# A change to a kernel

A Trainium2 kernel in raw Bass. Each change is traced through the code before it is run; then its result is given, and at the end why.

## The inputs

From the reference program:

~~~python
D_MODEL = 1024
BATCH = 1
SEQ = 256
DEPTH = 2
N_EVEN = (DEPTH + 1) // 2
N_ODD = DEPTH // 2
D_HYENA = D_MODEL // 2
HYENA_ORDER = 2
SHORT_CONV = 3
FILTER_EMB = 33
FILTER_ORDER = 64
DECAY_FAST_PCT = 0.3
DECAY_SLOW_PCT = 1.5
DECAY_TARGET = 1e-2
HEAD_DIM = 64
N_Q_HEADS = (D_MODEL - D_HYENA) // HEAD_DIM
N_KV_HEADS = 2
WINDOW = 128
BLOCK = 128
D_IN0 = (HYENA_ORDER + 1) * D_HYENA + (N_Q_HEADS + 2 * N_KV_HEADS) * HEAD_DIM
RWKV_HEAD = 64
RWKV_HEADS = D_MODEL // RWKV_HEAD
LORA_W = 64
LORA_A = 64
LORA_G = 160
GN_EPS = 64e-5
D_FF = 2816
NORM_EPS = 1e-6
kernel_name = 'hybrid_hyena_swa_rwkv7_macaron_encoder'
~~~

The reference program's inputs, by name, type and shape:

~~~text
x: float32 [1, 256, 1024]
ffn1_norm: float32 [2, 1024]
ffn1_wg: float32 [2, 1024, 2816]
ffn1_wu: float32 [2, 1024, 2816]
ffn1_wd: float32 [2, 2816, 1024]
mix_norm: float32 [2, 1024]
ffn2_norm: float32 [2, 1024]
ffn2_wg: float32 [2, 1024, 2816]
ffn2_wu: float32 [2, 1024, 2816]
ffn2_wd: float32 [2, 2816, 1024]
ab_w_in: float32 [1, 1024, 2304]
ab_conv_w: float32 [1, 3, 1536]
ab_conv_b: float32 [1, 1536]
hy_f1_w: float32 [1, 33, 64]
hy_f1_b: float32 [1, 64]
hy_f2_w: float32 [1, 64, 64]
hy_f2_b: float32 [1, 64]
hy_f3_w: float32 [1, 64, 64]
hy_f3_b: float32 [1, 64]
hy_f4_w: float32 [1, 64, 1024]
hy_sin_freq: float32 [1, 64]
hy_bias: float32 [1, 512]
attn_q_norm: float32 [1, 64]
attn_k_norm: float32 [1, 64]
attn_sink: float32 [1, 8]
ab_w_out: float32 [1, 1024, 1024]
rw_mu: float32 [1, 6, 1024]
rw_w_r: float32 [1, 1024, 1024]
rw_w_k: float32 [1, 1024, 1024]
rw_w_v: float32 [1, 1024, 1024]
rw_w_o: float32 [1, 1024, 1024]
rw_w0: float32 [1, 2, 1024]
rw_w1: float32 [1, 2, 1024, 64]
rw_w2: float32 [1, 2, 64, 1024]
rw_a0: float32 [1, 2, 1024]
rw_a1: float32 [1, 2, 1024, 64]
rw_a2: float32 [1, 2, 64, 1024]
rw_g1: float32 [1, 1024, 160]
rw_g2: float32 [1, 160, 1024]
rw_k_k: float32 [1, 1024]
rw_k_a: float32 [1, 1024]
rw_r_k: float32 [1, 16, 64]
rw_ln_w: float32 [1, 1024]
rw_ln_b: float32 [1, 1024]
~~~

## The kernel

This version passes the check below. Parts that the changes do not touch are left out, as marked.

~~~python
import math
from contextlib import ExitStack
import numpy as np
import concourse.bass as bass
from concourse import mybir
P = 128
C = 1024
L = 256
CT = C // P
F = 2816
FT = F // P
HT = 4
NQ, NKV, HD = 8, 2, 64
LORA_G = 160
CH = 64
NCH = L // CH
NU = 2 * NCH
# ... lines 18 to 20 left out
FFN_STEPS = FT + 1
# ... lines 22 to 34 left out
OUT_AT = [(0, 0), (0, 1), (0, 2), (1, 0), (1, 1), (2, 0), (2, 1), (2, 2)]
O_AT = [(0, 2), (1, 0), (1, 1), (1, 2), (2, 0), (2, 1), (3, 0), (3, 1)]
def blocks_in(s):
    for s0 in S_FFN:
        if s in (s0, s0 + 1, s0 + FT):
# ... lines 40 to 52 left out
_cn = [("ones", P), ("ident", P), ("istack", CH), ("blockones", P), ("sel", CT * 16), ("selt", CT * P), ("perm", P),
       ("first", 2 * CH), ("first_incl", 2 * P), ("strict_incl", 2 * P), ("level", len(LEVELS) * CH), ("tri", len(LEVELS) * CH), ("reset", L)]
# ... lines 55 to 69 left out
def build(nc, io):
# ... lines 71 to 77 left out
    with ctx:
# ... lines 79 to 122 left out
        par_full, feat_full, x_full, ones_full, fw_full, win_full, dft_full, rest_full = (
            sem(f"{n}_full") for n in "par feat x ones fw win dft rest".split())
# ... lines 125 to 141 left out
        def split_hi(act, s, slot=None, uses=None, whole=True):
# ... lines 143 to 152 left out
        def split_lo(dve, s, slot=None):
            slot = s % 2 if slot is None else slot
            cut, _ = parts(s)
            dve.wait_ge(hi_ready, s + 1)
            nc.vector.tensor_tensor(WL[:, slot, :cut], raw[:, slot, :cut],
                                    WH[:, slot, :cut].bitcast(fp32), ALU.subtract).then_inc(lo_ready, 1)
        def split_last(pool, s, slot=None, eng=None, order=False):
# ... lines 160 to 166 left out
        def pool_ffn(pool, s0):
            p0 = s0 % 2
# ... lines 169 to 175 left out
            with pool.Fori(0, (FT - 4) // 2) as i:
                for u in range(2):
                    split_last(pool, s0 + 2 * i + (4 + u), slot=(p0 + u) % 2)
            split_last(pool, s0 + FT)
        def next_hi(act, s):
            if s < STEPS:
                split_hi(act, s)
        def next_lo(dve, s):
            if s < STEPS:
                split_lo(dve, s)
# ... lines 186 to 190 left out
        def three(out_ap, lo_off, slot, xh, xl, start, stop, rows=slice(0, P), m=P, **kw):
# ... lines 192 to 196 left out
        def project(out_ap, slot, b, inp=None, wait=None):
# ... lines 198 to 214 left out
        def pe_down(pe, slot, b, par_, first, last=False):
# ... lines 216 to 263 left out
        def pe_ffn(pe, n, s0, q0):
            p0 = s0 % 2
# ... lines 266 to 269 left out
            def step(f, o, first=False):
                s, slot = s0 + f, (p0 + o) % 2
# ... lines 272 to 282 left out
            step(2, 0, first=True)
            with pe.Fori(0, (FT - 4) // 2) as i:
                for u in range(2):
                    step(2 * i + (3 + u), (1 + u) % 2)
            step(FT - 1, (FT - 1) % 2)
            pe.wait_ge(lo_ready, s0 + FT + 1)
            pe.wait_ge(pl_ready, q0 + FT - 1)
            pe_down(pe, (s0 + FT) % 2, 0, FT % 2, False)
            pe.wait_ge(lo_last, s0 + FT + 1)
            pe.wait_ge(pl_ready, q0 + FT)
            pe_down(pe, (s0 + FT) % 2, 1, (FT - 1) % 2, False, last=True)
# ... lines 294 to 318 left out
        def dve_norm_in(dve, n, gain, residual=None, weights=None):
# ... lines 320 to 326 left out
            if weights is not None:
                next_lo(dve, weights)
# ... lines 329 to 347 left out
            nc.scalar.activation(std[:, :], stats_bank(n)[:, 0:L], ACT.Sqrt, bias=eps6[:, 0:1], scale=1.0 / C).then_inc(std_ready, 1)
        def dve_root(dve, n):
            dve.wait_ge(std_ready, n + 1)
            nc.vector.reciprocal(rstd[:, :], std[:, :]).then_inc(rstd_ready, 1)
        def act_ffn(act, n, s0, q0):
            p0 = s0 % 2
            next_hi(act, s0 + 1)
            if n:
                act_squares(act)
            def copy(f, o):
                act.wait_ge(blocks_done, 3 * s0 + 3 * f + 2)
                nc.scalar.activation(gus[o], gu_bank[:, o, :, L:2 * L], ACT.Copy).then_inc(gx_ready, 1)
            def rest(f, o):
                act.wait_ge(gs_ready, q0 + f + 1)
                nc.scalar.activation(sg[:, o, :], gus[o][:, 0, :], ACT.Silu).then_inc(sg_ready, 1)
                act.wait_ge(prod_ready, q0 + f + 1)
                act.wait_ge(blocks_done, 3 * s0 + 3 * f + 3)
                nc.scalar.activation(PH[:, o, :], prod[:, o, :], ACT.Copy).then_inc(ph_ready, 1)
            def glue(f, o):
                copy(f, o)
                rest(f, o)
            if n:
                copy(0, 0)
                next_hi(act, s0 + 2)
            else:
                act_filter_sin(act, 2)
                copy(0, 0)
                act_sqrt_table(act)
            act_root(act, n)
            nc.scalar.activation(small[:, 62:63], eps6[:, 0:1], ACT.Silu)
            if n == 0:
                next_hi(act, s0 + 2)
                act_filter_abs(act)
            if n == 0:
                rest(0, 0)
# ... lines 383 to 402 stand in the diff
        def dve_ffn(dve, n, s0, q0, own):
            p0 = s0 % 2
            next_lo(dve, s0 + 1)
            if n:
                split_last(dve, s0 + 1, eng=nc.vector, order=True)
            dve_sums(dve, own, n)
            both = rstd[:, :].rearrange("p (o t) -> p o t", o=1).broadcast_to([P, 2, L])
            def sums(f, o):
                dve.wait_ge(gx_ready, q0 + f + 1)
                nc.vector.tensor_tensor(gus[o], gu_bank[:, o, :, 0:L], gus[o], ALU.add).then_inc(gsum_ready, 1)
            def rest(f, o):
                if isinstance(f, int) and f == 0:
                    dve.wait_ge(rstd_ready, n + 1)
                dve.wait_ge(gsum_ready, q0 + f + 1)
                nc.vector.tensor_tensor(gus[o], gus[o], both, ALU.mult).then_inc(gs_ready, 1)
                dve.wait_ge(sg_ready, q0 + f + 1)
                dve.wait_ge(gs_ready, q0 + f + 1)
                nc.vector.tensor_tensor(prod[:, o, :], sg[:, o, :], gus[o][:, 1, :], ALU.mult).then_inc(prod_ready, 1)
                dve.wait_ge(ph_ready, q0 + f + 1)
                nc.vector.tensor_tensor(PL[:, o, :], prod[:, o, :], PH[:, o, :].bitcast(fp32), ALU.subtract)\
                    .then_inc(pl_ready, 1)
            def glue(f, o):
                sums(f, o)
                rest(f, o)
            sums(0, 0)
            if n == 0:
                dve_filter_window(dve, Own(dve, flt_own), n)
                next_lo(dve, s0 + 2)
                dve_filter_max(dve)
            else:
                next_lo(dve, s0 + 2)
                split_last(dve, s0 + 2, eng=nc.vector)
                dve_root(dve, n)
            rest(0, 0)
            if n == 0:
# ... lines 438 to 453 stand in the diff
        def bank_done(dve, s, n, j):
            if j == 0:
                dve.wait_ge(down_first, n + 1)
            else:
                dve.wait_ge(blocks_done, 3 * s + j)
        def dve_residual(dve, s, n, j):
            bank_done(dve, s, n, j)
            nc.vector.scalar_tensor_tensor(
                out=X[:, 2 * j:2 * j + 2, :], in0=DN[j][:, :].rearrange("p (a n) -> p a n", a=2), scalar=0.5,
                in1=X[:, 2 * j:2 * j + 2, :], op0=ALU.mult, op1=ALU.add).then_inc(x_ready, 1)
        eps6 = sb("eps6", [P, 4])
        NORM_TILES = [0, CT, 2 * CT, 3 * CT, None, 4 * CT]
        arena_offset = -(-nc.sbuf_base // 32) * 32
        arena = sb("arena", [P, ARENA])
        at = [0]
        def place(n):
            at[0] += n
            assert at[0] <= ARENA
            return arena[:, at[0] - n:at[0]]
        hcst = place(NHC)
        fw = place(NFW)
        HRI = place(4 * 512).rearrange("p (i k c) -> p i k c", i=2, k=2)
        TM = XSQ[:, :, :].rearrange("p k t -> p (k t)").rearrange("p (i c) -> p i c", i=4)
        U3 = place(4 * (L + 2)).rearrange("p (m t) -> p m t", t=L + 2)
        UQ = place(6 * L).rearrange("p (m t) -> p m t", t=L)
        UC = place(12 * L).rearrange("p (m t) -> p m t", t=L)
        YRI = [a[:, n:n + 4, :].rearrange("p m t -> p (m t)").rearrange("p (k c) -> p k c", k=2) for a, n in ((UQ, 0), (UC, 4))]
        ZT = place(2 * 512).rearrange("p (a c) -> p a c", a=2)
        QN = place(4 * L).rearrange("p (m t) -> p m t", t=L)
        KN = place(2 * L).rearrange("p (m t) -> p m t", t=L)
        PT = place(2 * 512).rearrange("p (o b q) -> p o b q", o=2, b=2)
        place(-(arena_offset // 4 + at[0]) % 8)
        hx2 = nc.alloc_sbuf_tensor_at("hx2", [P, HT, 2, L], f32r, offset=arena_offset + 4 * at[0])
        place(HT * 2 * L)
        AH, AL = hx2[:, :, 0, :], hx2[:, :, 1, :]
# ... lines 489 to 663 left out
        def pe_mix0(pe):
# ... lines 665 to 781 left out
            def out(k, m):
                b = (0 if k >= HT else 4) + m // 2
                xh, xl = (AH[:, k - HT, :], AL[:, k - HT, :]) if k >= HT else (HH[:, k, :], HL[:, k, :])
                step, at = OUT_AT[b]
                return three(half(OUTB[m // 2], m), at * BLK + (m % 2 * HT + k % HT) * P, (S_OUT + step) % 2, xh, xl,
# ... lines 787 to 825 left out
        def act_mix0(act):
            A = nc.scalar.activation
            act_squares(act)
            next_hi(act, S_IN + 1)
# ... lines 830 to 849 left out
            for j in range(18):
# ... lines 851 to 869 left out
                if j and j % 3 == 0:
                    next_hi(act, S_IN + j // 3 + 1)
# ... lines 872 to 880 left out
            next_hi(act, S_OUT + 1)
            next_hi(act, S_OUT + 2)
# ... lines 883 to 891 left out
        def dve_mix0(dve, own):
            tt, stt, ts = nc.vector.tensor_tensor, nc.vector.scalar_tensor_tensor, nc.vector.tensor_scalar
            split_last(dve, S_IN, eng=nc.vector, order=True)
            dve_sums(dve, own, 1)
            next_lo(dve, S_IN + 1)
# ... lines 897 to 903 left out
            def evacuate(j):
# ... lines 905 to 908 left out
                tt(u_home(j), u_home(j) if j < 3 else ub(j), rstd[:, :], ALU.mult).then_inc(u_ready, 1)
# ... lines 910 to 921 left out
            def norm():
                dve.wait_ge(bc_done, 1)
                for j in range(5):
# ... lines 925 to 927 left out
                    else:
                        own(ts(UQ[:, j, :], UQ[:, j, :], pcol("k_gain"), HD ** -0.5, ALU.mult, ALU.mult))
                        own.settle()
                        tt(KN[:, 0, :], UQ[:, j, :], half(BCAST[j], j), ALU.mult).then_inc(qn_ready, 1)
# ... lines 932 to 942 left out
            def shares(h):
                o = h % 2
                dve.wait_ge(ex_ready, h + 1)
                own(tt(aden, asum, aes, ALU.add))
# ... lines 947 to 952 left out
            def values(t):
                dve.wait_ge(mix_hh, t + 1)
                tt(AL[:, t, :], bank[2][:, 0:L], AH[:, t, :].bitcast(fp32), ALU.subtract).then_inc(mix_hl, 1)
            def times_filter(k):
                dve.wait_ge(zf_done, k + 1)
                for n in range(4):
                    i, o = ((0, 0), (1, 1), (0, 1), (1, 0))[n]
                    own(tt(TM[:, n, :], HRI[:, i, k, :], SPEC[k][o][:, :], ALU.mult))
                own.settle()
                own(tt(YRI[0][:, k, :], TM[:, 0, :], TM[:, 1, :], ALU.subtract))
                ins = tt(YRI[1][:, k, :], TM[:, 2, :], TM[:, 3, :], ALU.add)
# ... lines 964 to 968 left out
            for j in range(18):
# ... lines 970 to 981 left out
                if j > 1 and j % 3 == 1:
                    next_lo(dve, S_IN + j // 3 + 1)
# ... lines 984 to 991 left out
            next_lo(dve, S_OUT + 1)
            next_lo(dve, S_OUT + 2)
            for c in range(HT):
# ... lines 995 to 1002 left out
                tt(y, y, UC[:, c, :], ALU.mult).then_inc(ym_ready, 1)
# ... lines 1004 to 1036 left out
        def per_unit(n=NU, w=CH, pools=None):
            return splace(n * w, pools).rearrange("p (u s) -> p u s", s=w)
        def pair(n=NU, w=CH):
            return [per_unit(n, w), per_unit(n, w, fixed)]
        CE = splace(2 * L, front)
        AR = [per_unit(NU, 2 * CH, pools).rearrange("p u (i t) -> p u i t", i=2) for pools in (front, fixed)]
        BQ = pair(NU, 2 * CH)
        AQ, KTK, BTK = pair(), pair(), pair()
        VTK = pair(NCH)
        QF = per_unit(pools=fixed)
# ... lines 1047 to 1050 left out
        SQ, VQ, SW, WQ = (splace(NCH * CH, odd[1:2]).rearrange("p (c s) -> p c s", c=NCH) for _ in range(4))
        GM = splace(NCH * CH, odd[2:]).rearrange("p (c s) -> p c s", c=NCH)
        zpools = [[scan3, 4 * L, 0]] + odd + fixed
        XL = [splace(NCH * CH, odd[2:] if n < 3 else odd[1:2]).rearrange("p (c s) -> p c s", c=NCH)
              for n in range(len(LEVELS))]
        ZB = splace(NCH * CH, zpools).rearrange("p (c s) -> p c s", c=NCH)
# ... lines 1057 to 1064 left out
        blockones, istack = ccols("blockones", P), ccols("istack", CH)
        def mask64(name, off):
            return ccols(name, CH, off).rearrange("p (o s) -> p o s", o=1).broadcast_to([P, NCH, CH])
        def mask(name, z):
            return ccols(name, P, z * P).rearrange("p (o s) -> p o s", o=1).broadcast_to([P, NCH, P])
        def by_unit(a):
            return a.rearrange("p (u t) -> p u t", t=CH)
# ... lines 1072 to 1082 left out
        ka_ready, c_ready, e_ready = sem("ka_ready"), sem("c_ready"), sem("e_ready")
        tm_ready, rb_ready, bo_done, bo_read = sem("tm_ready"), sem("rb_ready"), sem("bo_done"), sem("bo_read")
        kd_ready, al_ready, be_ready, vc_ready = sem("kd_ready"), sem("al_ready"), sem("be_ready"), sem("vc_ready")
        tr_done, tr_ready, a_done, a_ready = sem("tr_done"), sem("tr_ready"), sem("a_done"), sem("a_ready")
        aq_done, aq_read, bq_done, abd_ready = sem("aq_done"), sem("aq_read"), sem("bq_done"), sem("abd_ready")
        xl_ready, z_done, zb_ready, d_done, t_ready, v_ready, w_ready, gm_ready = (
            sem(n) for n in "xl_ready z_done zb_ready d_done t_ready v_ready w_ready gm_ready".split())
        qf_ready = sem("qf_ready")
        r_done, r_ready, uu_done, uu_ready, y_done, s_done, s_ready = (
            sem(n) for n in "r_done r_ready uu_done uu_ready y_done s_done s_ready".split())
# ... lines 1093 to 1109 left out
        def pe_row_block(pe, slot, b, outs, i, k, wait=None):
# ... lines 1111 to 1142 left out
        def pe_mix1(pe):
# ... lines 1144 to 1179 left out
            for i in range(NCH):
                pe_r_whole(pe, CT - 1, 1, i)
# ... lines 1182 to 1184 left out
                pe_s(pe, CT - 1, 1, i)
                pe_y(pe, CT - 1, 1, i)
# ... lines 1187 to 1201 left out
        def at64(n, w=CH):
# ... lines 1203 to 1206 left out
        def pe_tr_wait(pe, t, n):
            if n:
                pe.wait_ge(tr_ready, 3 * t + n)
            else:
                pe.wait_ge(a_ready, 2 * t + 2)
                pe.wait_ge(vc_ready, t + 1)
        def pe_tr(pe, p, n, cs):
            src = (VC, by_unit(KD[p]), by_unit(BB[p]))[n]
            for c in cs:
                last = heads(bank[7], at64(c), src[:, c], istack)
            return last
        def pe_r_wait(pe, t, i):
# ... lines 1219 to 1221 left out
            else:
                pe.wait_ge(tr_ready, 3 * t + 3)
                pe.wait_ge(t_ready, 6 * t + 6)
                pe.wait_ge(a_ready, 2 * t + 2)
        def pe_r(pe, p, i, z, value):
            u = units(i)[z]
            if value:
                return heads(bank[4], at64(z), BQ[p][:, u, 0:CH], VTK[p][:, u % NCH], start=i == 0)
            return heads(bank[4], at64(z), AR[p][:, u, 0], SCH[i % 2][:, z], stop=False)
        def pe_r_whole(pe, t, p, i):
            pe_r_wait(pe, t, i)
            for z in range(2):
                if i:
                    pe_r(pe, p, i, z, False)
                last = pe_r(pe, p, i, z, True)
            last.then_inc(r_done, 1)
        def pe_u(pe, t, i):
            pe.wait_ge(r_ready, 4 * t + i + 1)
            if i == 0:
                pe.wait_ge(qf_ready, 2 * t + 2)
            for z, u in enumerate(units(i)):
                last = heads(bank[4], at64(2 + z), QF[:, u], RCH[:, z])
            last.then_inc(uu_done, 1)
        def pe_s(pe, t, p, i):
            if i == NCH - 1:
                return
            pe.wait_ge(uu_ready, 4 * t + i + 1)
            if i:
                heads(bank[4], slice(4 * CH, 6 * CH), istack, SCH[i % 2].rearrange("p z v -> p (z v)"), stop=False)
            for z, u in enumerate(units(i)):
                dst, cols = bank[4], at64(4 + z)
                heads(dst, cols, KTK[p][:, u], VTK[p][:, u % NCH], start=i == 0, stop=False)
                last = heads(dst, cols, BTK[p][:, u], UCH[:, z], start=False, stop=i == 0 or z == 1)
            last.then_inc(s_done, 1)
        def pe_y(pe, t, p, i):
            if i == 0:
                pe.wait_ge(yt_ready, t + 1)
                pe.wait_ge(gn_c, t) if t else None
                pe.wait_ge(gn_root, 1) if t == CT - 2 else None
                pe.wait_ge(bs_ready, t + 1)
                for c in range(NCH):
                    heads(bank[6], at64(c), VTK[p][:, c], BSUM[:, c], start=c == 0, stop=False)
            pe.wait_ge(uu_ready, 4 * t + i + 1)
            for z, u in enumerate(units(i)):
                c = u % NCH
                if i:
                    heads(bank[6], at64(c), SCH[i % 2][:, z], AR[p][:, u, 1], start=False, stop=False)
                last = heads(bank[6], at64(c), UCH[:, z], AQ[p][:, u], start=False, stop=i == NCH - 1 and z == 1)
            last.then_inc(y_done, 1)
        ZBANK, DBANK, BQBANK = (bank[0], bank[2]), (bank[1], bank[3]), (bank[5], bank[7])
        def pe_tile(pe, t, p, chunks, ahead):
# ... lines 1273 to 1276 left out
            if not (isinstance(t, int) and t == 0):
                pe.wait_ge(t_ready, 6 * t)
# ... lines 1279 to 1281 left out
                    last = heads(DBANK[z], at64(c, P), beta[:, u], both(p, u))
                last.then_inc(aq_done, 1)
            for z in range(2):
                for c in range(NCH):
                    u = z * NCH + c
                    last = heads(ZBANK[z], at64(c), AR[p][:, u, 0], beta[:, u])
                last.then_inc(a_done, 1)
            pe.wait_ge(be_ready, 2 * t + 2)
            if isinstance(t, int) and t == 0:
                pe.wait_ge(va_read, 2)
            else:
                pe.wait_ge(a_ready, 2 * t)
                pe.wait_ge(bo_read, t)
                pe.wait_ge(gt_ready, t) if t > 1 else None
            for z in range(2):
                for c in range(NCH):
                    u = z * NCH + c
                    last = heads(BQBANK[z], at64(c, P), kappa[:, u], both(p, u))
                last.then_inc(bq_done, 1)
            def zee(n):
                pe.wait_ge(xl_ready, 5 * t + n + 1)
                pe.wait_ge(v_ready, 5 * t + n + 1)
                for c in range(NCH):
                    last = heads(ZBANK[0], at64(c), XL[n][:, c], VQ[:, c])
                last.then_inc(z_done, 1)
            def update(n):
                pe.wait_ge(zb_ready, 5 * t + n + 1)
                if n == 0:
                    pe.wait_ge(aq_read, 2 * t + 1)
                pe.wait_ge(w_ready, 5 * t + n + 1)
                for c in range(NCH):
                    last = heads(DBANK[0], at64(c), WQ[:, c], ZB[:, c])
                last.then_inc(d_done, 1)
            if chunks:
                pe_r_whole(pe, t - 1, q, 0)
# ... lines 1317 to 1338 stand in the diff
                    pe_spread(pe, n // 2 - 1)
            if t:
                pe_mean(pe, t - 1)
                pe_gate(pe, t)
        def tile_of(a, j, z=0, n=1):
            return a[:, bass.ds(z * CT * L + j * L, L)]
        def act_operands(act, t, part):
            A, cp = nc.scalar.activation, ACT.Copy
            if part == 0:
                if not (isinstance(t, int) and t == 0):
                    act.wait_ge(al_ready, 2 * t)
                for z in range(2):
                    last = A(KAT[:, z * L:(z + 1) * L], tile_of(AG, t, z), ACT.Identity,
                             bias=small[:, bass.ds(24 + t, 1)], scale=par[:, bass.ds(COL["k_a"] + t, 1)])
                last.then_inc(ka_ready, 1)
            elif part == 1:
                if not (isinstance(t, int) and t == 0):
                    act.wait_ge(tr_done, 3 * t - 2)
                A(VC[:, :, :], tile_of(V, t).rearrange("p (c s) -> p c s", c=NCH), cp).then_inc(vc_ready, 1)
                act.wait_ge(c_ready, t + 1)
                if not (isinstance(t, int) and t == 0):
                    act.wait_ge(be_ready, 2 * t)
                A(E1[:, :], CE[:, :], ACT.Exp, scale=-DECAY).then_inc(e_ready, 1)
                A(E3[:, :], CI[:, :], ACT.Exp, scale=DECAY).then_inc(e_ready, 1)
            elif part == 2:
                act.wait_ge(kd_ready, t + 1)
                A(E2[:, :], CI[:, :], ACT.Exp, scale=-DECAY).then_inc(e_ready, 1)
        def act_etot(act, t, p):
            A = nc.scalar.activation
            ci = CI[:, :].rearrange("p (z c t) -> p z c t", z=2, c=NCH)
            if t > 1:
                act.wait_ge(s_ready, 6 * t - 6)
            for z in range(2):
                last = A(etot[p][:, z * NCH:(z + 1) * NCH], ci[:, z, :, (CH - 1) if z == 0 else 0], ACT.Exp, scale=-DECAY)
            last.then_inc(e_ready, 1)
        def act_tr(act, t, p, n):
            act.wait_ge(tr_done, 3 * t + n + 1)
            dst = (VTK, KTK, BTK)[n][p]
            src = bank[7][:, 0:(NCH if n == 0 else NU) * CH].rearrange("p (c s) -> p c s", s=CH)
            nc.scalar.activation(dst[:, :, :], src, ACT.Copy).then_inc(tr_ready, 1)
        def act_s(act, t, p, i):
            if i == NCH - 1:
                return
            act.wait_ge(s_done, 3 * t + i + 1)
            for z, u in enumerate(units(i)):
                nc.scalar.activation(SCH[(i + 1) % 2][:, z, :], bank[4][:, at64(4 + z)], ACT.Copy, scale=etot[p][:, u:u + 1])\
                    .then_inc(s_ready, 1)
        def act_tile(act, t, p, chunks, ahead):
            A, cp, q = nc.scalar.activation, ACT.Copy, 1 - p
            act.wait_ge(a_done, 2 * t + 1)
            if t:
                act.wait_ge(xl_ready, 5 * t)
            A(GM, z_bank(0), cp).then_inc(abd_ready, 1)
            if ahead:
                act_operands(act, t + 1, 0)
            if chunks:
                act.wait_ge(e_ready, 4 * t)
            for n in range(len(LEVELS)):
                step = chunks and n < NCH
                act.wait_ge(z_done, 5 * t + n + 1)
# ... lines 1399 to 1410 stand in the diff
                    act_high(act, 0)
            if t:
                act_gate(act, t)
                act_square_y(act, t - 1)
            if t == CT - 2:
                A(small[:, 61:62], eps6[:, 1:2], ACT.Sqrt)
        def z_bank_of(b):
            return b[:, 0:NCH * CH].rearrange("p (c s) -> p c s", s=CH)
        def z_bank(z):
            return z_bank_of(ZBANK[z])
        def dve_prefix(dve, own, t):
            dve_sums_in_chunk(dve, own, t)
            dve_sums_past_chunk(dve, own, t)
        def dve_sums_in_chunk(dve, own, t):
            if not (isinstance(t, int) and t == 0):
                dve.wait_ge(e_ready, 4 * t)
                dve.wait_ge(al_ready, 2 * t)
            for z in range(2):
                own(nc.vector.tensor_tensor_scan(out=(CI if z == 0 else CE)[:, z * L:(z + 1) * L], data0=ccols("reset", L),
                                                 data1=tile_of(LW, t, z), initial=0.0, op0=ALU.mult, op1=ALU.add))
        def dve_sums_past_chunk(dve, own, t):
            tt, z2 = nc.vector.tensor_tensor, slice(L, 2 * L)
            own.settle()
            own(tt(CE[:, 0:L], CI[:, 0:L], tile_of(LW, t, 0), ALU.subtract))
            p1 = CE[:, z2].rearrange("p (c t) -> p c t", c=NCH)
            own(nc.vector.tensor_copy(small[:, 32:36], p1[:, :, CH - 1]))
            own.settle()
            own(tt(p1, small[:, 32:36].rearrange("p (c o) -> p c o", o=1).broadcast_to([P, NCH, CH]), p1, ALU.subtract))
            own.settle()
            tt(CI[:, z2], CE[:, z2], tile_of(LW, t, 1), ALU.add).then_inc(c_ready, 1)
        def dve_kb(dve, own, t, p):
            tt = nc.vector.tensor_tensor
            dve.wait_ge(ka_ready, t + 1)
            if not (isinstance(t, int) and t < 2):
                dve.wait_ge(tr_done, 3 * t - 3)
            for z in range(2):
                own(tt(BB[p][:, z * L:(z + 1) * L], tile_of(AG, t, z), tile_of(KK, t), ALU.mult))
                ins = tt(KD[p][:, z * L:(z + 1) * L], KAT[:, z * L:(z + 1) * L], tile_of(K, t), ALU.mult)
# ... lines 1449 to 1451 left out
        def dve_rb(dve, t):
            dve.wait_ge(tm_ready, t + 1)
            nc.vector.scalar_tensor_tensor(out=RB, in0=tile_of(R, t), scalar=par[:, bass.ds(COL["r_k"] + t, 1)], in1=TMPK,
                                           op0=ALU.mult, op1=ALU.mult).then_inc(rb_ready, 1)
        def dve_bonus(dve, t):
            dve.wait_ge(bo_done, t + 1)
            dve.wait_ge(kd_ready, t + 1)
            nc.vector.scalar_tensor_tensor(out=tile_of(K, t), in0=bank[7][:, 0:L], scalar=0.5, in1=tile_of(V, t),
                                           op0=ALU.mult, op1=ALU.mult).then_inc(bo_read, 1)
        def dve_alpha(dve, t, p):
            c4 = lambda a: a.rearrange("p (c t) -> p c t", c=NCH)
            dve.wait_ge(e_ready, 4 * t + 1)
            for z in range(2):
                ins = nc.vector.scalar_tensor_tensor(out=AR[p][:, z * NCH:(z + 1) * NCH, 0, :], in0=c4(tile_of(KK, t)),
                                                     scalar=-1.0, in1=c4(E1[:, z * L:(z + 1) * L]), op0=ALU.mult, op1=ALU.mult)
            ins.then_inc(al_ready, 1)
            dve.wait_ge(e_ready, 4 * t + 3)
            for z in range(2):
                ins = nc.vector.tensor_tensor(AR[p][:, z * NCH:(z + 1) * NCH, 1, :], c4(tile_of(R, t)),
                                              c4(E2[:, z * L:(z + 1) * L]), ALU.mult)
            ins.then_inc(al_ready, 1)
        def dve_rc(dve, t, i):
            dve.wait_ge(r_done, 4 * t + i + 1)
            nc.vector.tensor_copy(RCH[:, :, :], bank[4][:, 0:P].rearrange("p (z v) -> p z v", z=2)).then_inc(r_ready, 1)
        def dve_uc(dve, t, i):
            dve.wait_ge(uu_done, 4 * t + i + 1)
            nc.vector.tensor_copy(UCH[:, :, :], bank[4][:, P:2 * P].rearrange("p (z v) -> p z v", z=2)).then_inc(uu_ready, 1)
        def dve_yt(dve, t):
            dve.wait_ge(y_done, 4 * t + 4)
            dve.wait_ge(rb_ready, t + 1)
            nc.vector.tensor_scalar(tile_of(R, t), bank[6][:, 0:L], 1.0, None, ALU.mult).then_inc(yt_ready, 1)
        def dve_tile(dve, t, p, chunks, ahead, own):
            tt, q = nc.vector.tensor_tensor, 1 - p
            eye = istack.rearrange("p (o s) -> p o s", o=1).broadcast_to([P, NCH, CH])
            def units_of(b):
                return b[:, :].rearrange("p (c s) -> p c s", c=NCH)
            def factors(n):
                dve.wait_ge(t_ready, 6 * t + n + 1)
                tt(VQ, SQ, mask64("tri", n * CH), ALU.mult).then_inc(v_ready, 1)
            def turned(n):
                own(nc.vector.transpose(SW.rearrange("p c s -> p (c s)"), SQ.rearrange("p c s -> p (c s)")))
                own.settle()
                tt(WQ, SW, mask64("tri", n * CH), ALU.mult).then_inc(w_ready, 1)
            def put_where(dst, name, off, data):
                return nc.vector.copy_predicated(dst, mask64(name, off).bitcast(mybir.dt.int32), data)
            if t:
                dve.wait_ge(qf_ready, 2 * t)
            dve.wait_ge(aq_done, 2 * t + 1)
            own(tt(SQ, units_of(DBANK[0])[:, :, 0:CH], mask64("first_incl", 0), ALU.mult))
            dve.wait_ge(aq_done, 2 * t + 2)
            own.settle()
            own(put_where(SQ, "first_incl", P, units_of(DBANK[1])[:, :, 0:CH]))
            own.settle()
            tt(SQ, SQ, eye, ALU.add).then_inc(t_ready, 1)
            factors(0)
            dve.wait_ge(a_done, 2 * t + 2)
            dve.wait_ge(abd_ready, t + 1)
            put_where(GM, "strict_incl", 0, z_bank(1)).then_inc(gm_ready, 1)
# ... lines 1510 to 1537 stand in the diff
                    dve_sums_past_chunk(dve, own, t + 1)
                if not ahead and n == 0:
                    dve_head_rec(dve, 0)
                if not ahead and n == 2:
# ... lines 1542 to 1555 stand in the diff
                dve_center(dve, t - 1)
        def pool_mix0(pool):
            def gate(c):
                pool.wait_ge(cz_ready, 2 * c + 2)
                nc.gpsimd.tensor_tensor(UC[:, 8 + c, :], UC[:, 8 + c, :], UC[:, 4 + c, :], ALU.mult).then_inc(z_ready, 1)
            for s in range(1, 4):
                split_last(pool, S_IN + s, order=s == 1)
            gate(0)
            split_last(pool, S_IN + 4)
            gate(1)
            split_last(pool, S_IN + 5)
            gate(2)
            gate(3)
            for s in range(S_OUT, S_FFN[1]):
                split_last(pool, s)
        def pool_last(pool):
            pool.wait_ge(qf_ready, 2 * CT)
            pool.wait_ge(t_ready, 6 * CT)
            for b, hi, lo in ((1, hi_ready, lo_ready), (2, hi_last, lo_last)):
                c = slice(b * BLK, (b + 1) * BLK)
                pool.wait_ge(hi, S_O + 2)
                pool.wait_ge(lo, S_O + 1)
                nc.gpsimd.tensor_tensor(WL[:, 1, c], raw[:, 1, c], WH[:, 1, c].bitcast(fp32), ALU.subtract).then_inc(lo, 1)
            for s in range(S_O + 2, S_FFN[3]):
                split_last(pool, s)
        def pool_operands(pool, t, p, part):
            g = nc.gpsimd.tensor_tensor
            if part == 0:
                pool.wait_ge(kd_ready, t + 1)
                pool.wait_ge(e_ready, 4 * t + 2)
                g(BB[p], BB[p], E3, ALU.mult).then_inc(be_ready, 1)
            else:
                if not (isinstance(t, int) and t == 0):
                    pool.wait_ge(bo_done, t)
                g(TMPK, KD[p][:, 0:L], KD[p][:, L:2 * L], ALU.add).then_inc(tm_ready, 1)
                pool.wait_ge(tm_ready, t + 1)
                g(KD[p], KD[p], E3, ALU.mult).then_inc(be_ready, 1)
        def pool_tile(pool, t, p, ahead):
            for n in range(len(LEVELS)):
# ... lines 1595 to 1598 left out
                nc.gpsimd.tensor_tensor(XL[n], GM, mask64("level", n * CH), ALU.mult).then_inc(xl_ready, 1)
            pool.wait_ge(a_ready, 2 * t + 2)
            if t:
                pool.wait_ge(y_done, 4 * (t - 1) + 1)
            nc.gpsimd.tensor_tensor(BSUM[:, :, :], BQ[p][:, 0:NCH, CH:P], BQ[p][:, NCH:NU, CH:P], ALU.add).then_inc(bs_ready, 1)
            if ahead:
                for part in range(2):
                    pool_operands(pool, t + 1, 1 - p, part)
        def act_mix1(act):
# ... lines 1608 to 1612 left out
            next_hi(act, S_RKV + 1)
# ... lines 1614 to 1646 left out
            for n in range(2, RKV_STEPS):
# ... lines 1648 to 1653 left out
                next_hi(act, S_RKV + n)
# ... lines 1655 to 1688 left out
            def act_step(t, p, c, a):
                act_tile(act, t, p, c, a)
                if not c:
                    next_hi(act, S_O)
            tiles(act_step)
            act.wait_ge(e_ready, 4 * CT)
            for i in range(NCH - 1):
                act_row_high(act, i)
                act_s(act, CT - 1, 1, i)
                act_high(act, i + 1)
            act_groupnorm(act)
        def dve_mix1(dve, own):
            V_ = nc.vector
            tt, ts, stt = V_.tensor_tensor, V_.tensor_scalar, V_.scalar_tensor_tensor
            def low(n):
                split_lo(dve, S_RKV + n)
                low_last(n)
            def low_last(n):
# ... lines 1707 to 1710 left out
                tt(WL[:, s % 2, cut:end], raw[:, s % 2, cut:end], WH[:, s % 2, cut:end].bitcast(fp32), ALU.subtract)\
                    .then_inc(lo_last, 1)
            def normed(k):
# ... lines 1714 to 1716 left out
                own(tt(XX[:, k, :], H[:, k, 0:L], H[:, k, 2:L + 2], ALU.add))
# ... lines 1718 to 1727 left out
            def lo(i):
                dve.wait_ge(mx_hh, i + 1)
                tt(HL[:, i % 4, :], xi[:, i % 4, :], HH[:, i % 4, :].bitcast(fp32), ALU.subtract).then_inc(mx_hl, 1)
# ... lines 1731 to 1736 left out
            def lo_triple(j):
                dve.wait_ge(xt_hh, j + 1)
                tt(TL[j // 2 % 2][:, j % 2, :, :], XT[:, j % 4, :, :], TH[:, j % 4, :, :].bitcast(fp32), ALU.subtract)\
                    .then_inc(xt_hl, 1)
            for j in range(4):
                dve_residual(dve, S_FFN[2] + FT, 2, j)
# ... lines 1743 to 1751 left out
            for k in range(1, CT):
# ... lines 1753 to 1755 left out
                if k == 2:
                    split_lo(dve, S_RKV + 1)
# ... lines 1758 to 1765 left out
            for n in range(2, RKV_STEPS):
# ... lines 1767 to 1771 left out
                if n == 8:
                    for i in range(2):
                        dve.wait_ge(lr_hi, i + 1)
                        tt(PL[:, i, :], HID[:, i, :], PH[:, i, :].bitcast(fp32), ALU.subtract).then_inc(lr_lo, 1)
# ... lines 1776 to 1790 left out
            tt(GL[:, :, :], GS[:, :, :], GH[:, :, :].bitcast(fp32), ALU.subtract).then_inc(lr_lo, 1)
# ... lines 1792 to 1802 left out
            dve_alpha(dve, 0, 0)
# ... lines 1804 to 1806 left out
            dve_rb(dve, 0)
            dve.wait_ge(va_read, 2)
            def dve_step(t, p, c, a):
                dve_tile(dve, t, p, c, a, own)
                if not c:
                    next_lo(dve, S_O)
            tiles(dve_step)
            for i in range(NCH):
                dve_rc(dve, CT - 1, i)
                dve_uc(dve, CT - 1, i)
# ... lines 1817 to 1857 left out
        def pe_o(pe, k, ms):
            step, b = O_AT[k]
            s = S_O + step
# ... lines 1861 to 1924 left out
        def act_groupnorm(act):
            next_hi(act, S_O + 2)
# ... lines 1927 to 1931 left out
            for s in (3, 4):
                next_hi(act, S_O + s)
# ... lines 1934 to 1942 left out
        def dve_normal(dve, own, j):
            tt, y = nc.vector.tensor_tensor, ytile(j)
# ... lines 1945 to 1949 left out
            own(tt(y, y, K[:, j * L:(j + 1) * L], ALU.add))
            own.settle()
            dve.wait_ge(gt_ready, j + 1)
            tt(y, y, GT[:, j, :], ALU.mult).then_inc(ym_ready, 1)
# ... lines 1954 to 1957 left out
        def dve_row_low(dve):
            dve.wait_ge(row_hi, 1)
            dve.wait_ge(qf_ready, 2 * CT)
            dve.wait_ge(t_ready, 6 * CT)
            nc.vector.tensor_tensor(WL[:, 1, 0:BLK], raw[:, 1, 0:BLK], WH[:, 1, 0:BLK].bitcast(fp32), ALU.subtract)\
                .then_inc(row_lo, 1)
        def dve_groupnorm(dve, own):
            dve_normal(dve, own, 4)
            dve_yt(dve, CT - 1)
            dve.wait_ge(lo_ready, S_O + 2)
            next_lo(dve, S_O + 2)
# ... lines 1969 to 1976 left out
            next_lo(dve, S_O + 3)
            next_lo(dve, S_O + 4)
# ... lines 1979 to 1983 left out
        def _(sp):
# ... lines 1985 to 2002 left out
            for first, end in ((2, S_O + 1), (S_O + 3, STEPS)):
                if first == S_O + 3:
# ... lines 2005 to 2007 left out
                    sp.wait_ge(tr_done, 3 * CT)
# ... lines 2009 to 2029 left out
        def _(pe):
# ... lines 2031 to 2034 left out
            pe_ffn(pe, 2, S_FFN[1], FT)
            pe_ffn(pe, 3, S_FFN[2], 2 * FT)
            pe_mix1(pe)
            pe_ffn(pe, 5, S_FFN[3], 3 * FT)
        @block.scalar
        def _(act):
# ... lines 2041 to 2043 left out
            next_hi(act, 0)
# ... lines 2045 to 2050 left out
            next_hi(act, S_OUT + 3)
            act_norm_in(act, 2, ("ffn2_norm", 0))
            act_ffn(act, 2, S_FFN[1], FT)
            act_norm_in(act, 3, ("ffn1_norm", CT))
            act_ffn(act, 3, S_FFN[2], 2 * FT)
            act_mix1(act)
            act_norm_in(act, 5, ("ffn2_norm", CT))
            act_ffn(act, 5, S_FFN[3], 3 * FT)
# ... lines 2059 to 2076 left out
        def _(dve):
# ... lines 2078 to 2082 left out
            next_lo(dve, 0)
# ... lines 2084 to 2087 left out
            dve_norm_in(dve, 1, ("mix_norm", 0), lambda j: dve_residual(dve, S_FFN[0] + FT, 0, j))
            dve_mix0(dve, own)
            dve_norm_in(dve, 2, ("ffn2_norm", 0), lambda j: dve_out(dve, j), S_OUT + 3)
            dve_ffn(dve, 2, S_FFN[1], FT, own)
            dve_norm_in(dve, 3, ("ffn1_norm", CT), lambda j: dve_residual(dve, S_FFN[1] + FT, 1, j))
            dve_ffn(dve, 3, S_FFN[2], 2 * FT, own)
            dve_mix1(dve, own)
            dve_norm_in(dve, 5, ("ffn2_norm", CT), lambda j: dve_o(dve, j))
            dve_ffn(dve, 5, S_FFN[3], 3 * FT, own)
            for j in range(4):
                dve_residual(dve, S_FFN[3] + FT, 4, j)
def _consts():
# ... lines 2100 to 2104 left out
    put("istack", np.tile(np.eye(CH), (2, 1)))
# ... lines 2106 to 2111 left out
    t, s = np.arange(CH)[:, None], np.arange(CH)[None, :]
    for z in range(2):
        pair = (t // 2 == s // 2) & ((t > s) if z == 0 else (t < s))
        before = (s < t) if z == 0 else (s > t)
        incl = np.tile((before | (s == t)).T * 1.0, (2, 1))
        put("first", np.tile(pair * 1.0, (2, 1)), z * CH)
        put("first_incl", np.concatenate([np.tile(pair.T * 1.0, (2, 1)), incl], 1), z * P)
        put("strict_incl", np.concatenate([np.tile(before.T * 1.0, (2, 1)), incl], 1), z * P)
    for n, b in enumerate(LEVELS):
        put("level", np.tile(((t // (2 * b) == s // (2 * b)) & (t // b != s // b)) * 1.0, (2, 1)), n * CH)
        put("tri", np.tile(((t // b == s // b) & np.where(t // b % 2, t <= s, t >= s)) * 1.0, (2, 1)), n * CH)
    put("reset", np.tile((np.arange(L) % CH != 0) * 1.0, (P, 1)))
    return c
def _hconsts():
# ... lines 2126 to 2135 left out
    tt = (t.astype(f32) / f32(L - 1)).astype(f32)
    deltas = np.abs(np.linspace(math.log(1e-2) / 1.5, math.log(1e-2) / 0.3, 512).astype(f32))
    put("window", np.exp((-tt[:, None] * deltas[None, :]).astype(np.float64)))
# ... lines 2139 to 2143 left out
    feat = np.concatenate([tt[:, None], np.cos(ang), -np.sin(ang)], axis=1)
    c[:FILTER_EMB, HC["feat"]:HC["feat"] + L] = feat.T
    return c
def _blocks(i):
# ... lines 2148 to 2152 left out
    for n, (name, layer) in enumerate((("ffn1", 0), ("ffn2", 0), ("ffn1", 1), ("ffn2", 1))):
        g, u, d = (i[f"{name}_{k}"][layer] for k in ("wg", "wu", "wd"))
        for f in range(FT):
            st[S_FFN[n] + f, :, 0] = col(g, f)
            st[S_FFN[n] + f, :, 1] = col(u, f)
            st[S_FFN[n] + min(f + 2, FT), :, 2 if f < FT - 2 else f - (FT - 2)] = d[f * P:(f + 1) * P]
# ... lines 2159 to 2164 left out
    for b in range(CT):
        step, at = OUT_AT[b]
        st[S_OUT + step, :, at] = halves(i["ab_w_out"][0], 2 * (b % 4), 1 if b < 4 else 0)
# ... lines 2168 to 2183 left out
    for k in range(CT):
        step, at = O_AT[k]
        st[S_O + step, :, at] = i["rw_w_o"][0][k * P:(k + 1) * P]
# ... lines 2187 to 2230 left out
~~~

## The check

Each version is built for the chip and then run in the instruction-level simulator with its race detector on. The run must end, and the outputs must be finite and agree with the reference within bounds. A version can fail by a data race, a semaphore race, a deadlock, NaN or inf, wrong values, a read of memory that it has not written, or a refusal by the build. The simulator fills memory that was never written with NaN and refuses most reads of bytes that still belong to an earlier tile.

## Change 1, to the kernel above

~~~diff
--- before.py
+++ after.py
@@ -383,20 +383,27 @@
                 act_filter_out(act)
                 glue(1, 1)
                 next_hi(act, s0 + 3)
+                glue(2, 0)
+                next_hi(act, s0 + 4)
             else:
                 split_hi(act, s0 + 3, whole=False)
                 rest(0, 0)
                 copy(1, 1)
                 split_hi_last(s0 + 3, (s0 + 3) % 2)
                 rest(1, 1)
-            glue(2, 0)
-            f0 = 4
+                copy(2, 0)
+                next_hi(act, s0 + 4)
+                rest(2, 0)
+            glue(3, 1)
+            f0 = 5
             with act.Fori(0, (FT - f0) // 2) as i:
                 for u in range(2):
                     s = s0 + 2 * i + (f0 + u)
-                    slot = (p0 + u) % 2
+                    slot = (p0 + 1 + u) % 2
                     split_hi(act, s, slot=slot, uses=16 * i + 16 * ((s0 + f0 + u) // 2 + 1))
-                    glue(2 * i + (f0 - 1 + u), (1 + u) % 2)
+                    glue(2 * i + (f0 - 1 + u), u)
+            next_hi(act, s0 + FT - 1)
+            glue(FT - 2, 0)
             next_hi(act, s0 + FT)
             glue(FT - 1, (FT - 1) % 2)
             next_hi(act, s0 + FT + 1)
@@ -438,16 +445,23 @@
                 dve_filter_out(dve, Own(dve, flt_own, 5))
                 glue(1, 1)
                 next_lo(dve, s0 + 3)
+                glue(2, 0)
+                next_lo(dve, s0 + 4)
             else:
                 sums(1, 1)
                 next_lo(dve, s0 + 3)
                 rest(1, 1)
-            glue(2, 0)
-            f0 = 4
+                sums(2, 0)
+                next_lo(dve, s0 + 4)
+                rest(2, 0)
+            glue(3, 1)
+            f0 = 5
             with dve.Fori(0, (FT - f0) // 2) as i:
                 for u in range(2):
-                    split_lo(dve, s0 + 2 * i + (f0 + u), slot=(p0 + u) % 2)
-                    glue(2 * i + (f0 - 1 + u), (1 + u) % 2)
+                    split_lo(dve, s0 + 2 * i + (f0 + u), slot=(p0 + 1 + u) % 2)
+                    glue(2 * i + (f0 - 1 + u), u)
+            next_lo(dve, s0 + FT - 1)
+            glue(FT - 2, 0)
             next_lo(dve, s0 + FT)
             glue(FT - 1, (FT - 1) % 2)
             next_lo(dve, s0 + FT + 1)
@@ -1317,22 +1331,22 @@
             for n in range(len(LEVELS)):
                 step = chunks and n < NCH
                 zee(n)
-                if step and n:
-                    pe_r_whole(pe, t - 1, q, n)
                 if step and n == 0:
                     pe_u(pe, t - 1, 0)
                 if not ahead and n == 0:
                     pe_ss(pe, bank[6], range(CT - 2))
+                if chunks and n:
+                    pe_s(pe, t - 1, q, n - 1)
+                    pe_y(pe, t - 1, q, n - 1)
                 update(n)
                 if step and n:
+                    pe_r_whole(pe, t - 1, q, n)
+                if 0 < n < 4:
+                    pe_tr_wait(pe, t, n - 1)
+                    pe_tr(pe, p, n - 1, range(NCH if n == 1 else NU)).then_inc(tr_done, 1)
+                if step and n:
                     pe_u(pe, t - 1, n)
-                if n < 3:
-                    pe_tr_wait(pe, t, n)
-                    pe_tr(pe, p, n, range(NCH if n == 0 else NU)).then_inc(tr_done, 1)
-                if step:
-                    pe_s(pe, t - 1, q, n)
-                    pe_y(pe, t - 1, q, n)
-                if n == 3:
+                if n == 4:
                     pe.wait_ge(tr_ready, 3 * t + 3)
                     pe_bonus(pe, t)
                 if not ahead and n in (2, 4):
@@ -1399,12 +1413,12 @@
                 A(ZB, z_bank(0), cp).then_inc(zb_ready, 1)
                 if not ahead and n == 0:
                     act_head_root(act, 0, bank[6])
-                if n < 3:
-                    act_tr(act, t, p, n)
-                if step:
-                    act_s(act, t - 1, q, n)
+                if chunks and n:
+                    act_s(act, t - 1, q, n - 1)
                 if ahead and n in (2, 3):
                     act_operands(act, t + 1, n - 1)
+                if 0 < n < 4:
+                    act_tr(act, t, p, n - 1)
                 if ahead and n == 3:
                     act_etot(act, t + 1, q)
                 if not ahead and n == 3:
@@ -1510,28 +1524,35 @@
             turned(0)
             if chunks:
                 dve_rc(dve, t - 1, 0)
-            for z in range(2):
+            def query_mask(z):
                 tt(AQ[p][:, z * NCH:(z + 1) * NCH, :], units_of(DBANK[z])[:, :, CH:P], mask64("first_incl", z * P + CH),
                    ALU.mult).then_inc(aq_read, 1)
-            for z in range(2):
-                dve.wait_ge(bq_done, 2 * t + z + 1)
-                tt(BQ[p][:, z * NCH:(z + 1) * NCH, :], units_of(BQBANK[z]), mask("strict_incl", z), ALU.mult).then_inc(a_ready, 1)
+            query_mask(0)
             for n in range(len(LEVELS)):
                 step = chunks and n < NCH
-                if step and n:
-                    dve_rc(dve, t - 1, n)
+                if step and n == 0:
+                    dve_uc(dve, t - 1, 0)
                 dve.wait_ge(d_done, 5 * t + n + 1)
                 tt(SQ, SQ, z_bank_of(DBANK[0]), ALU.add).then_inc(t_ready, 1)
                 if n < len(LEVELS) - 1:
                     factors(n + 1)
                 else:
-                    dve.wait_ge(t_ready, 6 * t + n + 2)
-                    for z in range(2):
-                        tt(QF[:, z * NCH:(z + 1) * NCH, :], SQ, mask64("strict_incl", z * P + CH), ALU.mult).then_inc(qf_ready, 1)
-                if step:
-                    dve_uc(dve, t - 1, n)
+                    if chunks:
+                        dve_yt(dve, t - 1)
+                    if ahead:
+                        dve_alpha(dve, t + 1, q)
+                if step and n:
+                    dve_rc(dve, t - 1, n)
                 if n < len(LEVELS) - 1:
                     turned(n + 1)
+                if step and n:
+                    dve_uc(dve, t - 1, n)
+                if n == 0:
+                    query_mask(1)
+                    for z in range(2):
+                        dve.wait_ge(bq_done, 2 * t + z + 1)
+                        tt(BQ[p][:, z * NCH:(z + 1) * NCH, :], units_of(BQBANK[z]), mask("strict_incl", z), ALU.mult)\
+                            .then_inc(a_ready, 1)
                 if ahead and n == 0:
                     dve_sums_in_chunk(dve, own, t + 1)
                 if ahead and n == 1:
@@ -1542,14 +1563,12 @@
                     dve_normal(dve, own, 0)
                 if ahead and n == 2:
                     dve_kb(dve, own, t + 1, q)
-                if n == 3:
-                    if chunks:
-                        dve_yt(dve, t - 1)
-                    dve_bonus(dve, t)
-                    if ahead:
-                        dve_alpha(dve, t + 1, q)
-                if ahead and n == 4:
-                    dve_rb(dve, t + 1)
+            for z in range(2):
+                dve.wait_ge(t_ready, 6 * t + 6)
+                tt(QF[:, z * NCH:(z + 1) * NCH, :], SQ, mask64("strict_incl", z * P + CH), ALU.mult).then_inc(qf_ready, 1)
+            dve_bonus(dve, t)
+            if ahead:
+                dve_rb(dve, t + 1)
             if not ahead:
                 dve_low(dve, 0)
             if t:
~~~

### Trace

1. Hunks in order.
- `act_ffn`: steps 2 and 3 are peeled, `f0` goes 4 to 5, and slot and `o` parity shift. For n>0, `next_hi(s0+4)` moves between copy(2) and rest(2).
- `dve_ffn`: the mirror of that (WL, gus, PL).
- `pe_tile`: s and y of chunk n-1 move to level n. r(n) follows update(n), tr shifts to n=1..3, and bonus to n=4 (banks 4, 6, 7).
- `act_tile`: `act_s(n-1)`; `act_tr(n-1)` after the operands.
- `dve_tile`: AQ masks are split, BQ masks move into n=0, and rc/uc move. yt and alpha go to n=4, and QF, bonus and rb go after the loop.

2. FFN counts. FT=22 and f0=5 give (22-5)//2=8 trips.
- Trip i=0: split s0+5 in slot (p0+1)%2, glue(4,0); then split s0+6 in slot p0, glue(5,1).
- Trip i=3: splits s0+11 and s0+12, glues 10 and 11.
- Trip i=7: splits s0+19 and s0+20, glues 18 and 19.
- Tail: splits s0+21, glue(20,0), s0+22, glue(21,1), s0+23. Every split and glue occurs once.
- `uses=16*i+16*((s0+f0+u)//2+1)` equals 16*(s//2+1) for the real s. Parity o equals f%2 throughout.

3. Can the n>0 early split of s0+4 deadlock? Its slot belonged to s0+2, whose down block uses product 0. `rest(0,0)` on both engines precedes it, and so does `split_last(dve, s0 + 2...)`. PE needs product 2 only in step 4. DVE issues `sums(2,0)`, which meets ACT's copy(2), then `split_lo` waits `hi_ready, s+1`. No cycle appears. The release wait inside `split_hi` is left out; the existing early `split_hi(s0+3)` before copy(1,1) shows that calls come ahead of rest's block wait.

4. Tile level 0 for a middle t, say t=3, q tile 2. PE runs r(2,0), zee(0), u(2,0), update(0). DVE runs rc(0), `query_mask(0)`, then uc(0) before `d_done` 16. u(0) needs `qf_ready` 6, which tile 2's tail gives. update(0) writes bank 1 after `aq_read, 2*t+1`=7, which is mask 0 of this tile. Bank 3's mask comes later. Is bank 3 rewritten first? The next tile's aq waits `t_ready, 6*t`=24, after mask 1 in DVE's FIFO. It closes.

5. BQ masks now follow d_done at n=0. PE's first transpose into bank 7 is at n=1 and waits `a_ready, 2*t + 2`=8. DVE reaches those masks needing only `bq_done` 8, issued before the loop. Neither a bank 7 collision nor a cycle follows.

6. Level 1. PE: zee(1), s(0) on `uu_ready` 9, y(0), update(1), r(1), tr(0), u(1). ACT: ZB(1), act_s(0), act_tr(0). DVE: d_done 17, SQ, factors(2), rc(1), turned(2), uc(1). r(1) needs act_s(0), which needs s(0), already issued. u(1) needs rc(1), which follows update(1). The order is consistent.

7. Level 2. ACT does ZB(2), act_s(1), then operands part 1. That part waits `tr_done, 3*t'-2`=10 for t'=4, which is tr(0) of tile 3, issued at level 1. `c_ready` 5 comes from DVE's level 1, and `be_ready` 8 from the previous tile's pool work. act_tr(1) follows, and PE asks for `tr_ready` 11 only at level 3.

8. Level 3. Operands part 2 waits `kd_ready` 5, set after uc(2) at DVE level 2; u(2) was issued in PE level 2. Then act_tr(2), then `act_etot`, whose wait `s_ready, 6 * t - 6` is 18 with t'=4. act_s(2) of tile 2 brings the total to exactly 18 earlier in that same level. etot[q] is therefore no longer being read.

9. Level 4. `act_s(3)` and `pe_s(3)` both return. PE: zee(4), y(3), update(4), then bonus on `tr_ready` 12. DVE yt waits `y_done` 12, already ahead of update(4). `dve_alpha(t+1, q)` rewrites AR[q]. Are r and y of tile t-1 still reading it? The preceding `dve_yt` waits all four y groups, and PE matmuls complete in order. For t=0 there is no old reader. Alpha needs `e_ready` 4t'+3, from ACT level 3.

10. Bank 4. Order remains r, u, s, then the next r, with `r_ready`, `uu_ready` and `s_ready` between PE writes and the DVE/ACT reads (the last wait's exact line in `pe_r_wait` is left out). Groups still start and finish in the old sequence, so the has_written rule on the Trainium skill's page "PSUM — Partial Sum Buffer" gives the same sums.

11. Chunk buffers. UCH for chunk n is written after u(n), behind y(n-1) on PE. SCH[1] is rewritten by act_s(2) after s(2); its readers r(1), s(1), y(1) are ahead of s(2). QF is rewritten after uc(3), hence after the last u. All are ordered by PE's completion order.

12. Tail of the DVE tile. `t_ready` counts 1+5=6, so the wait 6t+6 covers SQ before QF. Bonus waits `bo_done`; `dve_rb(t+1)` then overwrites RB after PE read it. `tm_ready` t+2 needs pool part 1, which waits `bo_done` t+1, already issued at PE level 4. The pool's y wait is y(0) of t-1, at PE level 1. PE's next bq needs `bo_read`, which that bonus supplies. Nothing circles.

13. Last tile, t=7. `pe_ss` fills bank 6 at n=0 and y(0) at n=1 waits `gn_root`, from ACT's n=0. yt and the bonus are not needed by `dve_normal(0)` at n=2 in the printed lines. `pe_spread`'s bank and waits are left out; its order against tr and y does change. No printed line gives a fault. After the tiles, `dve_rc`/`dve_uc` and PE's r/u/s/y for tile 7 are unchanged.

14. Tile 0 has chunks false: no rc, uc, s, y or yt; tr runs at n=1..3 on both PE and ACT with tr_done 1..3, and bonus at n=4 sees `tr_ready` 3.

15. Weighing: all counters balance and no new operand shape appears. The riskiest new access is alpha's write of AR[q] in the same tile that still consumes it; `dve.wait_ge(y_done, 4 * t + 4)` in `dve_yt` closes it. Remaining doubt sits in the unseen spread, mean and gate lines. A pass is forecast.

Verdict before the run: it passes the check (chance of passing: 77 in 100).

### Result

The version passed the check.

## Why change 1 passed

A near version failed with a data race:

~~~text
RaceCondition: Single-core race (core 0)
READ(scan2_51) without proper synchronization with prior op WRITE(scan2_51) which is DVE instruction #846, but this READ is only synchronized with DVE instructions through #843.
Prior Instruction I-9489 : DVE TensorTensor wait:S[e_ready]>=11 out=[dt.float32@scan2_51_set+2624:[[4096, 128], [128, 4], [1, 64]]] in=[dt.float32@arena_set+512:[[18390, 128], [1, 256]], dt.float32@XSQ_set+768:[[2048, 128], [1, 256]]] op=AluOpType.mult 
[cut]
~~~

From that version to this one:

~~~diff
--- before.py
+++ after.py
@@ -1538,7 +1538,8 @@
                     factors(n + 1)
                 else:
-                    dve.wait_ge(t_ready, 6 * t + n + 2)
-                    for z in range(2):
-                        tt(QF[:, z * NCH:(z + 1) * NCH, :], SQ, mask64("strict_incl", z * P + CH), ALU.mult).then_inc(qf_ready, 1)
+                    if chunks:
+                        dve_yt(dve, t - 1)
+                    if ahead:
+                        dve_alpha(dve, t + 1, q)
                 if step and n:
                     dve_rc(dve, t - 1, n)
@@ -1563,12 +1564,10 @@
                 if ahead and n == 2:
                     dve_kb(dve, own, t + 1, q)
-                if ahead and n == 3:
-                    dve_alpha(dve, t + 1, q)
-                if n == 4:
-                    if chunks:
-                        dve_yt(dve, t - 1)
-                    dve_bonus(dve, t)
-                    if ahead:
-                        dve_rb(dve, t + 1)
+            for z in range(2):
+                dve.wait_ge(t_ready, 6 * t + 6)
+                tt(QF[:, z * NCH:(z + 1) * NCH, :], SQ, mask64("strict_incl", z * P + CH), ALU.mult).then_inc(qf_ready, 1)
+            dve_bonus(dve, t)
+            if ahead:
+                dve_rb(dve, t + 1)
             if not ahead:
                 dve_low(dve, 0)
~~~

The easiest place to break is `dve_alpha(dve, t + 1, q)`. It rewrites `AR[q]`, the buffer from which PE still takes the chunks of tile t-1. `pe_y` reads `AR[p][:, u, 1]` for i > 0, and y(3) is now issued only at level 4. This version calls `dve_yt(dve, t - 1)` directly before alpha. Its `dve.wait_ge(y_done, 4 * t + 4)` makes DVE wait until all four y groups have completed.

The near version called alpha at n == 3 and reached `dve_yt` only at n == 4. Its message shows `e_ready>=11`, which is 4*2+3, so this is alpha for tile 2, issued in tile 1. The output has four runs of 64, which matches a write of `AR[0][:, ..., 1, :]`.

By the code, uc(3) and then four alpha writes stand in a row. DVE #843 is likely uc(3), and #846 the first R times E2 write. The read itself is cut off. It is likely PE's y(3), whose `uu_ready` wait covers DVE only through uc(3). Nothing ordered that read against alpha.

The rule, that a reader and a writer on different engines need a wait, comes from the message. The kernel before the change also ran `dve_yt` before alpha, both at n == 3.

The trace in hindsight. Step 9 decided it: it asked whether r and y of tile t-1 still read `AR[q]`, and closed that with `dve_yt`'s wait on all four y groups. The near run confirms that this order matters.

Step 5 has one false phrase, "needing only `bq_done` 8". At t=3 the DVE queue first passes the waits for `uu_done` 9 and `d_done` 16. PE issues u(0) and update(0) before its first transpose, so its finding of no cycle stands.

The other printed counts recompute correctly. Steps 3, 10 and 13 rested partly on left-out lines: the release wait in `split_hi`, the first lines of `pe_r_wait` (its `else` branch is printed), and the spread, mean and gate code. The pass settles these for the simulator only; the chip is not run.

To carry over. When a software pipeline delays the last consumer of a double buffer by a level, check that the next write to that buffer still comes after a wait on that consumer's final completion, here `y_done` ahead of `dve_alpha`.
